# A change to a kernel

A Trainium2 kernel in Tile for eight cores. Each change is traced through the code before it is run; then its result is given, and at the end why.

## The inputs

From the reference program:

~~~python
D_MODEL = 1024
BATCH = 1
SEQ = 512
DEPTH = 1
N_BRANCH = 3
POOL_WINDOWS = (2, 4, 8, 16)
POOL_WIDTH = D_MODEL // 2
POOL_GROUP = POOL_WIDTH // len(POOL_WINDOWS)
CONV_WIDTH = D_MODEL // 2
CONV_K = 3
HEAD_DIM = 64
ATTN_GROUPS = ((128, 1), (512, 4), (2048, 16))
HEADS_PER_GROUP = 4
N_HEADS = HEADS_PER_GROUP * len(ATTN_GROUPS)
ATTN_WIDTH = N_HEADS * HEAD_DIM
ATTN_OUT = HEADS_PER_GROUP * HEAD_DIM
ATTN_BLOCK = 128
D_FF = 4 * D_MODEL
EPS = 1e-6
MASK_VALUE = -1e30
OFF_POOL = 0
OFF_CONV_B = OFF_POOL + POOL_WIDTH
OFF_CONV_C = OFF_CONV_B + CONV_WIDTH
OFF_CONV_X = OFF_CONV_C + CONV_WIDTH
OFF_Q = OFF_CONV_X + CONV_WIDTH
OFF_K = OFF_Q + ATTN_WIDTH
OFF_V = OFF_K + ATTN_WIDTH
OFF_GATE = OFF_V + ATTN_WIDTH
IN_COLS = OFF_GATE + N_BRANCH * D_MODEL
kernel_name = "hybrid_pool_conv_dilated_attn_block"
_drawn_inputs = setup_float32
def setup_float32(seed: int = 0) -> dict:
    key = jax.random.key(0)
    ks = jax.random.split(key, 17)
    L, D = DEPTH, D_MODEL
    def nrm(k, shape, fan_in):
        return jax.random.normal(k, shape, jnp.float32) * (fan_in ** -0.5)
    def gain(k, shape):
        return 1.0 + 0.02 * jax.random.normal(k, shape, jnp.float32)
    return {
        "x": jax.random.normal(ks[0], (BATCH, SEQ, D), jnp.float32),
        "norm_mix": gain(ks[1], (L, D)),
        "w_in": nrm(ks[2], (L, D, IN_COLS), D),
        "b_gate": 0.01 * jax.random.normal(ks[3], (L, N_BRANCH * D), jnp.float32),
        "pool_mix": nrm(ks[4], (L, len(POOL_WINDOWS), POOL_GROUP, POOL_GROUP), POOL_GROUP),
        "pool_scale": gain(ks[5], (L, POOL_WIDTH)),
        "conv_w": nrm(ks[6], (L, CONV_K, CONV_WIDTH), CONV_K),
        "q_gain": gain(ks[7], (L, HEAD_DIM)),
        "k_gain": gain(ks[8], (L, HEAD_DIM)),
        "w_pool_up": nrm(ks[9], (L, POOL_WIDTH, D), POOL_WIDTH),
        "w_conv_out": nrm(ks[10], (L, CONV_WIDTH, D), CONV_WIDTH),
        "w_attn_up": nrm(ks[11], (L, ATTN_OUT, D), ATTN_OUT),
        "w_o": nrm(ks[12], (L, D, D), D),
        "norm_mlp": gain(ks[13], (L, D)),
        "w_ff1": nrm(ks[14], (L, D, D_FF), D),
        "w_ff2": nrm(ks[15], (L, D_FF, D), D_FF),
    }
def setup_float32(seed=0):
    import zlib
    import numpy as np
    out = dict(_drawn_inputs(seed))
    spreads = {}
    factors = {'norm_mix': 2.752,
     'b_gate': 21.853,
     'pool_scale': 28.255,
     'q_gain': 30.061,
     'k_gain': 30.652,
     'norm_mlp': 12.317}
    for name, (base, spread) in spreads.items():
        noise = np.random.default_rng([zlib.crc32(name.encode()), seed]).standard_normal(out[name].shape)
        drawn = base * np.exp(spread * noise) if base else spread * noise
        out[name] = __import__('jax').numpy.asarray(drawn.astype(out[name].dtype))
    for name, factor in factors.items():
        out[name] = (out[name] * factor).astype(out[name].dtype)
    return out
def setup_inputs():
    return {k: jnp.asarray(v).astype(jnp.bfloat16) for k, v in setup_float32(0).items()}
~~~

## The kernel

This version passes the check below.

~~~python
import ml_dtypes
import numpy as np
import concourse.bass as bass
from concourse import mybir
BF = mybir.dt.bfloat16
F32 = mybir.dt.float32
F16 = mybir.dt.float16
ALU = mybir.AluOpType
AF = mybir.ActivationFunctionType
AX = mybir.AxisListType
ET = mybir.EngineType
GROUPS = [list(range(8))]
ALL = ("core_a", "core_b", "hbm")
NEG = -1e30
EPS = 1e-6
def input_shard_spec():
    return {
        "conv_w": (None, None, ALL),
        "w_pool_up": (None, None, ALL),
        "w_conv_out": (None, None, ALL),
        "w_attn_up": (None, None, ALL),
        "w_o": (None, None, ALL),
        "w_ff1": (None, None, ALL),
        "w_ff2": (None, None, ALL),
    }
def _constants():
    bf = ml_dtypes.bfloat16
    ident = np.eye(128, dtype=np.float32)
    l = np.arange(128)
    dl = l[:, None] - l[None, :]
    def m0(drho):
        rel = 4 * dl + drho
        return np.where((rel >= 0) & (rel <= 128), 0.0, NEG)
    m1 = np.where(dl >= 0, 0.0, NEG)
    m2 = np.where((dl >= 0) & (dl % 4 == 0), 0.0, NEG)
    msk = np.zeros((2, 128, 2, 6, 128))
    for p in range(2):
        for r in range(2):
            for k in range(2):
                msk[p, :, r, k] = m0(r - k)
                msk[p, :, r, 2 + k] = m0(2 * p - 2 * (1 - p) + r - k)
            msk[p, :, r, 4] = m1
            msk[p, :, r, 5] = m2
    band = np.zeros((4, 128, 288), np.float32)
    for g in range(4):
        w = 2 ** (g + 1)
        s = np.arange(128)[:, None]
        t = np.arange(144)[None, :]
        inw = (t - s >= 0) & (t - s < w)
        first = inw / np.minimum(t + 1, w)
        rest = inw / w
        d = (t == s) * 1.0
        band[g, :, :144] = first - d
        band[g, :, 144:] = rest - d
    return ident.astype(bf), msk.reshape(2, 128, 1536).astype(bf), band.astype(bf)
def kernel(tc, ins, outs):
    nc = tc.nc
    out = outs[0]
    c_id, c_msk, c_band = (nc.inline_tensor(a, name=f"const{i}") for i, a in enumerate(_constants()))
    with (
        tc.sbuf_pool(name="w", bufs=1) as wp,
        tc.sbuf_pool(name="work", bufs=2) as sp,
        tc.psum_pool(name="mm", bufs=4) as pm,
        tc.psum_pool(name="tp", bufs=2) as pt,
        tc.psum_pool(name="sc", bufs=1) as ps,
    ):
        manual = tc.manual_schedule(engines={ET.PE, ET.Activation, ET.DVE, ET.Pool, ET.SP})
        manual.__enter__()
        ident = wp.tile([128, 128], BF, name="ident")
        nc.scalar.dma_start(out=ident[:], in_=c_id[:, :])
        vnm = wp.tile([8, 128], BF, name="vnm")
        nc.gpsimd.dma_start(out=vnm[:], in_=ins["norm_mix"][0].rearrange("(a p) -> a p", p=128))
        warm = wp.tile([128, 512], BF, name="warm")
        nc.vector.memset(warm[:], 0.0)
        epst = wp.tile([128, 1], F32, name="epst")
        nc.vector.memset(epst[:], EPS)
        scr = wp.tile([128, 1], F32, name="scr")
        nc.scalar.activation(scr[:], epst[:], AF.Sqrt)
        xr = ins["x"][0].rearrange("(l rho) d -> rho l d", rho=4)
        x_t = {}
        for r in range(2):
            for p in range(2):
                x_t[r, p] = wp.tile([128, 1024], BF, name=f"x{r}{p}")
                nc.sync.dma_start(out=x_t[r, p][:], in_=xr[2 * p + r])
        pid = nc.sync.partition_id()
        wiq = ins["w_in"][0].rearrange("(a p) n -> p a n", p=128)
        j = pid // 2
        par = pid % 2
        wq = wp.tile([128, 8, 9, 64], BF, name="wq")
        wcb = wp.tile([128, 8, 2, 64], BF, name="wcb")
        wxp = wp.tile([128, 8, 2, 64], BF, name="wxp")
        def head(base, g, slot):
            off = base + g * 256 + j * 64
            nc.sync.dma_start(out=wq[:, :, slot, :], in_=wiq[:, :, bass.ds(off, 64)])
        for base, g, slot in (
            (2816, 0, 0), (2816, 1, 1), (2816, 2, 2), (2048, 0, 3), (2048, 1, 4), (2048, 2, 5),
        ):
            head(base, g, slot)
        msk = wp.tile([128, 2, 768], BF, name="msk")
        nc.sync.dma_start(out=msk[:], in_=c_msk[bass.ds(par, 1)].rearrange("o p (r f) -> (o p) r f", r=2))
        nc.sync.dma_start(out=wxp[:, :, 0, :], in_=wiq[:, :, bass.ds(1536 + pid * 64, 64)])
        nc.sync.dma_start(out=wxp[:, :, 1, :], in_=wiq[:, :, bass.ds(pid * 64, 64)])
        nc.sync.dma_start(out=wcb[:, :, 0, :], in_=wiq[:, :, bass.ds(1024 + pid * 64, 64)])
        nc.sync.dma_start(out=wcb[:, :, 1, :], in_=wiq[:, :, bass.ds(512 + pid * 64, 64)])
        for base, g, slot in ((3584, 0, 6), (3584, 1, 7), (3584, 2, 8)):
            head(base, g, slot)
        band = wp.tile([128, 288], BF, name="band")
        nc.sync.dma_start(out=band[:], in_=c_band[bass.ds(j, 1)].rearrange("o p f -> (o p) f"))
        wg = wp.tile([128, 3, 8, 128], BF, name="wg")
        for e in range(3):
            nc.sync.dma_start(out=wg[:, e], in_=wiq[:, :, bass.ds(4352 + e * 1024 + pid * 128, 128)])
        mix = wp.tile([128, 4, 128], BF, name="mix")
        nc.sync.dma_start(out=mix[:], in_=ins["pool_mix"][0].rearrange("g c d -> c g d"))
        pup = wp.tile([128, 4, 128], BF, name="pup")
        nc.sync.dma_start(out=pup[:], in_=ins["w_pool_up"][0].rearrange("(g p) n -> p g n", p=128))
        wpc = wp.tile([128, 8, 128], BF, name="wpc")
        nc.sync.dma_start(out=wpc[64:128], in_=ins["w_conv_out"][0].rearrange("(a p) n -> p a n", p=64))
        wat = wp.tile([128, 4, 128], BF, name="wat")
        for h in range(2):
            nc.sync.dma_start(out=wat[64 * h : 64 * h + 64], in_=ins["w_attn_up"][0].rearrange("(a p) n -> p a n", p=64))
        wo = wp.tile([128, 8, 128], BF, name="wo")
        nc.sync.dma_start(out=wo[:], in_=ins["w_o"][0].rearrange("(a p) n -> p a n", p=128))
        vec = wp.tile([32, 128], BF, name="vec")
        nc.gpsimd.memset(vec[:], 0.0)
        pid_g = nc.gpsimd.partition_id()
        for h in range(2):
            nc.gpsimd.dma_start(out=vec[26:27, 64 * h : 64 * h + 64], in_=ins["q_gain"][:, :])
            nc.gpsimd.dma_start(out=vec[27:28, 64 * h : 64 * h + 64], in_=ins["k_gain"][:, :])
        nc.gpsimd.dma_start(out=vec[16:20, :], in_=ins["pool_scale"][0].rearrange("(a p) -> a p", p=128))
        nc.gpsimd.dma_start(out=vec[23:26, 0:64], in_=ins["conv_w"][0])
        nmlp = ins["norm_mlp"][0].rearrange("(a p) -> a p", p=128)
        nc.gpsimd.dma_start(out=vec[8:9, :], in_=nmlp[bass.ds(pid_g, 1), :])
        bg = ins["b_gate"][0].rearrange("(e n) -> e n", e=3)
        nc.gpsimd.dma_start(out=vec[20:23, :], in_=bg[:, bass.ds(pid_g * 128, 128)])
        pid_v = nc.vector.partition_id()
        par_v = pid_v % 2
        pid_a = nc.scalar.partition_id()
        par_a = pid_a % 2
        ones = wp.tile([128, 1], BF, name="ones")
        nc.vector.memset(ones[:], 1.0)
        ident2 = wp.tile([128, 128], BF, name="ident2")
        nc.vector.tensor_scalar(ident2[:], ident[:], 2.0, None, ALU.mult)
        idh = wp.tile([128, 128], F16, name="idh")
        nc.vector.tensor_copy(idh[:], ident[:])
        ue = wp.tile([64, 6, 128], BF, name="ue")
        nc.vector.memset(ue[:, 0:2, 0:1], 0.0)
        w1 = [wp.tile([128, 8, 256], BF, name=f"w1{h}") for h in range(2)]
        w1s = ins["w_ff1"][0].rearrange("(a p) n -> p a n", p=128)
        nc.sync.dma_start(out=w1[0][:], in_=w1s[:, :, 0:256])
        w2 = [wp.tile([128, 8, 2, 128], BF, name=f"w2{h}") for h in range(2)]
        w2s = ins["w_ff2"][0].rearrange("(r h p a) n -> h p r (a n)", r=8, h=2, a=2)
        def late(dst, src, mark):
            nc.gpsimd.memset(mark, 0.0)
            nc.sync.dma_start(out=dst, in_=src)
        pcs = wp.tile([128, 2, 2, 128], BF, name="pcs")
        pca = [wp.tile([128, 8, 256], BF, name=f"pca{r}") for r in range(2)]
        ys = [wp.tile([128, 128], BF, name=f"ys{r}") for r in range(2)]
        ya = [wp.tile([128, 8, 128], BF, name=f"ya{r}") for r in range(2)]
        ms = [wp.tile([128, 256], BF, name=f"ms{r}") for r in range(2)]
        ma = [wp.tile([128, 8, 256], BF, name=f"ma{r}") for r in range(2)]
        x1s = [wp.tile([128, 256], BF, name=f"x1s{r}") for r in range(2)]
        x1g = [wp.tile([128, 256], BF, name=f"x1g{r}") for r in range(2)]
        x1a = [wp.tile([128, 8, 256], BF, name=f"x1a{r}") for r in range(2)]
        sss = [wp.tile([128, 2], F32, name=f"sss{r}") for r in range(2)]
        ssa = [wp.tile([128, 8, 2], F32, name=f"ssa{r}") for r in range(2)]
        hid = [[wp.tile([128, 256], BF, name=f"hid{r}{m}") for m in range(4)] for r in range(2)]
        hida = [[wp.tile([128, 8, 256], BF, name=f"hida{r}{m}") for m in range(4)] for r in range(2)]
        fin = [wp.tile([128, 128], BF, name=f"fin{t}") for t in range(4)]
        fo = [wp.tile([128, 8, 128], BF, name=f"fo{t}") for t in range(4)]
        x1t = [wp.tile([128, 2, 128], BF, name=f"x1t{r}") for r in range(2)]
        shared = [*pca, *ya, *ma, *x1a, *ssa, *sum(hida, []), *fo]
        with tc.collective(replica_groups=GROUPS, shared_outs=[t[:] for t in shared], sems=27) as cc:
            sems = iter(cc.sems)
            def send(dst, src, **kw):
                s = next(sems)
                n = cc.remote_dma_broadcast_einops(dst, src, remote_sem=s, **kw)
                cc.wait_inc(s, n, acquire=[dst])
            AG = dict(repeat="R p f -> S p R f")
            mm = nc.tensor.matmul
            wps0 = pm.tile([128, 512], F32, name="wps0", tag="mm")
            def keep_warm(n, cols=256):
                for i in range(n):
                    mm(wps0[:, 0:cols], lhsT=warm[:, 0:128], rhs=warm[:, 0:cols], start=True, stop=True, skip_group_check=True)
            keep_warm(6, 512)
            vnp = pt.tile([128, 8], BF, name="vnp", tag="tp")
            nc.tensor.transpose(vnp[:], vnm[:], ident[0:8, 0:8])
            gmix = wp.tile([128, 8], F32, name="gmix")
            nc.vector.tensor_copy(gmix[:], vnp[:])
            hT = [wp.tile([128, 8, 2, 128], BF, name=f"hT{r}") for r in range(2)]
            ss4 = wp.tile([128, 2, 2], F32, name="ss4")
            for r in range(2):
                for p in range(2):
                    x = x_t[r, p]
                    sq = sp.tile([128, 1024], BF, name="sq")
                    nc.scalar.activation(sq[:], x[:], AF.Square, accum_out=ss4[:, p, r : r + 1])
            for r in range(2):
                for p in range(2):
                    x = x_t[r, p]
                    n = 8 if r == 0 else 6
                    tp = pt.tile([128, 8, 128], BF, name="tp", tag="tp")
                    tpb = tp if n == 8 else pm.tile([128, 8, 128], BF, name="tpb", tag="mm")
                    for k in range(8):
                        nc.tensor.transpose((tp if k < n else tpb)[:, k, :], x[:, 128 * k : 128 * k + 128], ident[:])
                    if r + p:
                        keep_warm(2)
                    slot = bass.ds(par_v if p == 0 else 1 - par_v, 1)
                    nc.vector.tensor_tensor(
                        hT[r][:, 0:n, slot, :].rearrange("p k o f -> p k (o f)"), tp[:, 0:n], gmix[:, 0:n].unsqueeze(2).to_broadcast([128, n, 128]), ALU.mult
                    )
                    slot = bass.ds(par_a if p == 0 else 1 - par_a, 1)
                    for k in range(n, 8):
                        nc.scalar.activation(hT[r][:, k, slot, :].rearrange("p o f -> p (o f)"), tpb[:, k], AF.Copy, scale=gmix[:, k : k + 1])
            pid_t = nc.tensor.partition_id()
            ms4 = wp.tile([128, 4], F32, name="ms4")
            nc.vector.tensor_scalar(ms4[:], ss4[:].rearrange("p a b -> p (a b)"), 1.0 / 1024, EPS, ALU.mult, ALU.add)
            rt4 = wp.tile([128, 4], F32, name="rt4")
            ebo = wp.tile([128, 4], F32, name="ebo")
            rxo = wp.tile([128, 4], F32, name="rxo")
            rx4 = wp.tile([128, 4], F32, name="rx4")
            rxh = wp.tile([128, 4], F16, name="rxh")
            for q in range(2):
                off = (par_v if q == 0 else 1 - par_v) * 2
                nc.vector.tensor_scalar(ebo[:, 2 * q : 2 * q + 2], ms4[:, bass.ds(off, 2)], EPS, None, ALU.mult)
            def own(r, k, q):
                return hT[r][:, k, q, :]
            v0 = wp.tile([128, 2, 2, 2, 64], BF, name="v0")
            v12 = wp.tile([128, 2, 2, 2, 64], BF, name="v12")
            ss_t, rn_t = {}, {}
            def rms_sum(key, src, n):
                sq = sp.tile([128, n, 64], F32, name=f"qsq{n}")
                nc.scalar.activation(sq[:], src, AF.Square)
                ss = ss_t[key] = wp.tile([128, n], F32, name=f"ss{key}")
                nc.vector.tensor_reduce(ss[:], sq[:], AX.X, ALU.add)
            def rms_root(key, bias):
                ss = ss_t[key]
                for lo, hi, b in bias:
                    nc.scalar.activation(ss[:, lo:hi], ss[:, lo:hi], AF.Sqrt, bias=ebo[:, b : b + 1], scale=1.0 / 64)
            def rms_scale(key, dst, src, n):
                rn = wp.tile([128, n], F32, name=f"rn{key}")
                nc.vector.reciprocal(rn[:], ss_t[key][:])
                nc.vector.tensor_tensor(dst, src, rn[:].unsqueeze(2).to_broadcast([128, n, 64]), ALU.mult)
            nk = [wp.tile([128, 3, 64], BF, name=f"nk{r}") for r in range(2)]
            nq = [wp.tile([128, 3, 64], BF, name=f"nq{r}") for r in range(2)]
            no = wp.tile([128, 2, 64], BF, name="no")
            kall = wp.tile([128, 6, 128], BF, name="kall")
            qall = [wp.tile([128, 2, 128], BF, name=f"qall{r}") for r in range(2)]
            rxb = wp.tile([128, 512], F32, name="rxb")
            qk = []
            for r in range(2):
                t = pm.tile([128, 3, 64], F32, name="qk", tag="mm")
                for k in range(8):
                    mm(t[:], lhsT=own(r, k, 0), rhs=wq[:, k, 0:3, :], start=k == 0, stop=k == 7)
                qk.append(t)
            rms_sum("k0", qk[0][:], 3)
            rms_root("k0", [(0, 3, 0)])
            rms_sum("k1", qk[1][:], 3)
            rms_scale("k0", nk[0][:], qk[0][:], 3)
            nc.scalar.activation(rt4[:], ms4[:], AF.Sqrt)
            qo = pm.tile([128, 2, 64], F32, name="qo", tag="mm")
            for r in range(2):
                for k in range(8):
                    mm(qo[:, r], lhsT=own(r, k, 1), rhs=wq[:, k, 0, :], start=k == 0 and r == 0, stop=k == 7, skip_group_check=True)
            rms_root("k1", [(0, 3, 1)])
            rms_sum("o", qo[:], 2)
            rms_scale("k1", nk[1][:], qk[1][:], 3)
            nc.vector.reciprocal(rx4[:], rt4[:])
            for q in range(2):
                off = (par_v if q == 0 else 1 - par_v) * 2
                nc.vector.tensor_copy(rxo[:, 2 * q : 2 * q + 2], rx4[:, bass.ds(off, 2)])
            nc.vector.tensor_scalar(rxh[:], rxo[:], 64.0, None, ALU.mult)
            qq = []
            qq2 = ps.tile([128, 1024], F32, name="s")
            for r in range(2):
                t = qq2[:, 512 * r : 512 * r + 192].rearrange("p (a b) -> p a b", b=64)
                for k in range(8):
                    mm(t, lhsT=own(r, k, 0), rhs=wq[:, k, 3:6, :], start=k == 0, stop=k == 7)
                qq.append(t)
            rms_root("o", [(0, 1, 2), (1, 2, 3)])
            rms_sum("q0", qq[0], 3)
            rms_scale("o", no[:], qo[:], 2)
            vps = pt.tile([128, 32], BF, name="vps", tag="tp")
            nc.tensor.transpose(vps[:], vec[:], ident[0:32, 0:32])
            vt = wp.tile([128, 32], F32, name="vt")
            nc.vector.tensor_copy(vt[:], vps[:])
            rms_root("q0", [(0, 3, 0)])
            rms_sum("q1", qq[1], 3)
            gain = wp.tile([128, 1], F32, name="gain")
            nc.vector.scalar_tensor_tensor(gain[:], vt[:, 26:27], 0.125, vt[:, 27:28], ALU.mult, ALU.mult)
            rms_scale("q0", nq[0][:], qq[0], 3)
            rms_root("q1", [(0, 3, 1)])
            def zmm(t, w, rs, ks):
                for k in ks:
                    for i, r in enumerate(rs):
                        mm(
                            t[:, 256 * i : 256 * i + 256], lhsT=w(k), rhs=hT[r][:, k].rearrange("p a b -> p (a b)"),
                            start=k == 0 and i == 0, stop=k == 7 and i == len(rs) - 1, skip_group_check=True,
                        )
            def nat(ap):
                return ap.rearrange("c (l p r) -> c r p l", p=2, r=2)
            def tok(ap):
                return ap.rearrange("c (r p l) -> c r p l", p=2, r=2)
            def flat(ap):
                return ap.rearrange("p a b -> p (a b)")
            wx = lambda k: flat(wxp[:, k])
            wc = lambda k: flat(wcb[:, k])
            def turnq(r):
                tq = pt.tile([128, 2, 128], BF, name="tq", tag="tp")
                nc.tensor.transpose(tq[:, 0], flat(nq[r][:, 0:2]), ident[:])
                nc.tensor.transpose(tq[:, 1], flat(nq[r][:, 1:3]), ident[:])
                nc.scalar.copy(qall[r][:, 0], tq[:, 0])
                nc.scalar.copy(qall[r][64:128, 1], tq[64:128, 1])
            pr, den, pT = {}, {}, {}
            def scores(r):
                s = ps.tile([128, 1024], F32, name="s")
                mm(s[:, 0:512], lhsT=qall[r][0:64, 0, :], rhs=flat(kall[0:64, 0:4]), start=True, stop=True, skip_group_check=True)
                mm(s[:, 512:640], lhsT=qall[r][64:128, 0, :], rhs=kall[64:128, r, :], start=True, stop=False, skip_group_check=True)
                mm(s[:, 640:768], lhsT=qall[r][64:128, 1, :], rhs=kall[64:128, 4 + r, :], start=False, stop=True, skip_group_check=True)
                nm = sp.tile([128, 1], F32, name="nm")
                sn = sp.tile([128, 768], F32, name="sn")
                nc.vector.tensor_tensor_reduce(
                    out=sn[:], in0=s[:, 0:768], in1=msk[:, r], scale=-1.0, scalar=3e38, op0=ALU.add, op1=ALU.min, accum_out=nm[:]
                )
                pr[r] = sp.tile([128, 768], BF, name="pr")
                den[r] = sp.tile([128, 1], F32, name="den")
                nc.scalar.activation(pr[r][:], sn[:], AF.Exp, bias=nm[:], scale=-1.0, accum_out=den[r][:])
            pn = {}
            def scale(r):
                rd = sp.tile([128, 1], F32, name="rd")
                nc.vector.reciprocal(rd[:], den[r][:])
                pn[r] = sp.tile([128, 768], BF, name="pn")
                nc.vector.tensor_scalar(pn[r][:], pr[r][:], rd[:], None, ALU.mult)
            def turn(r):
                tpp = pt.tile([128, 6, 128], BF, name="tpp", tag="tp")
                for i in range(6):
                    nc.tensor.transpose(tpp[:, i, :], pn[r][:, 128 * i : 128 * i + 128], ident[:])
                pT[r] = sp.tile([128, 6, 128], BF, name="pT")
                nc.scalar.copy(pT[r][:], tpp[:])
            def weigh(r):
                yp = pm.tile([128, 128], F32, name="yp", tag="mm")
                vs = [v0[:, 0, 0], v0[:, 0, 1], v0[:, 1, 0], v0[:, 1, 1], v12[:, r, 0], v12[:, r, 1]]
                for i in range(6):
                    mm(yp[:], lhsT=flat(vs[i]), rhs=pT[r][:, i, :], start=i == 0, stop=i == 5)
                nc.scalar.copy(ys[r][:], yp[:])
                send(ya[r][:], ys[r][:], **AG)
            tk = pt.tile([128, 6, 128], BF, name="tk", tag="tp")
            for r in range(2):
                nc.tensor.transpose(tk[:, r], nk[r][:, 0:2].rearrange("p a b -> p (a b)"), ident[:])
                nc.tensor.transpose(tk[:, 4 + r], nk[r][:, 1:3].rearrange("p a b -> p (a b)"), ident[:])
            rxp = pm.tile([128, 512], F32, name="rxp", tag="mm")
            for r in range(2):
                for p in range(2):
                    c = 256 * r + 128 * p
                    mm(rxp[:, c : c + 128], lhsT=rxh[:, 2 * p + r : 2 * p + r + 1].to_broadcast([128, 128]), rhs=idh[:],
                       start=r + p == 0, stop=r + p == 2, skip_group_check=True)
            nc.scalar.activation(rxb[:], rxp[:], AF.Copy, scale=1.0 / 64)
            for r in range(2):
                nc.tensor.transpose(tk[0:64, 2 + r], no[:, r], ident[:])
            nc.vector.tensor_scalar(kall[:, 0:2], tk[:, 0:2], gain[:], None, ALU.mult)
            nc.vector.tensor_scalar(kall[0:64, 2:4], tk[0:64, 2:4], gain[0:64], None, ALU.mult)
            nc.vector.tensor_scalar(kall[64:128, 4:6], tk[64:128, 4:6], gain[64:128], None, ALU.mult)
            rms_scale("q1", nq[1][:], qq[1], 3)
            zxp = pm.tile([128, 512], F32, name="z", tag="mm")
            zmm(zxp, wx, (0, 1), range(0, 3))
            turnq(0)
            nc.scalar.activation(scr[:], epst[:], AF.Exp)
            zmm(zxp, wx, (0, 1), range(3, 5))
            scores(0)
            zmm(zxp, wx, (0, 1), range(5, 7))
            turnq(1)
            zmm(zxp, wx, (0, 1), range(7, 8))
            vp = (par_v, 1 - par_v)
            up = wp.tile([64, 512], BF, name="up")
            for q in range(2):
                nc.vector.tensor_tensor(
                    nat(up[:])[:, :, bass.ds(vp[q], 1)].rearrange("c r o l -> c r (o l)"), tok(zxp[64:128])[:, :, q], tok(rxb[64:128])[:, :, q], ALU.mult
                )
            scale(0)
            xs = wp.tile([64, 512], BF, name="xs")
            nc.vector.tensor_tensor(xs[:], zxp[0:64], rxb[0:64], ALU.mult)
            zcb = pm.tile([128, 512], F32, name="z", tag="mm")
            zmm(zcb, wc, (0, 1), range(0, 5))
            scores(1)
            turn(0)
            zmm(zcb, wc, (0, 1), range(5, 8))
            cbn = wp.tile([128, 512], BF, name="cbn")
            nc.vector.tensor_tensor(cbn[:], zcb[:], rxb[:], ALU.mult)
            for q in range(2):
                nc.vector.tensor_tensor(ue[:, bass.ds(vp[q] * 2 + 2, 2)], tok(cbn[0:64])[:, :, q], tok(xs[:])[:, :, q], ALU.mult)
            nc.vector.tensor_copy(ue[:, 0:2, 1:128], ue[:, 4:6, 0:127])
            tu = pt.tile([128, 4, 64], BF, name="tu", tag="tp")
            for i in range(4):
                nc.tensor.transpose(tu[:, i, :], up[:, 128 * i : 128 * i + 128], ident[0:64, 0:64])
            ut = wp.tile([128, 4, 64], BF, name="ut")
            nc.scalar.copy(ut[:], tu[:])
            for r in range(2):
                b = pm.tile([128, 3, 64], F32, name="qv", tag="mm")
                for k in range(8):
                    mm(b[:], lhsT=own(r, k, 0), rhs=wq[:, k, 6:9, :], start=k == 0, stop=k == 7)
                nc.scalar.activation(v12[:, r], b[:, 1:3].unsqueeze(2).to_broadcast([128, 2, 2, 64]), AF.Copy, scale=rxo[:, r : r + 1])
                nc.scalar.activation(v0[:, 0, r], b[:, 0].unsqueeze(1).to_broadcast([128, 2, 64]), AF.Copy, scale=rxo[:, r : r + 1])
            o = pm.tile([128, 2, 64], F32, name="qvo", tag="mm")
            for r in range(2):
                for k in range(8):
                    mm(o[:, r], lhsT=own(r, k, 1), rhs=wq[:, k, 6, :], start=k == 0 and r == 0, stop=k == 7 and r == 1, skip_group_check=True)
            for r in range(2):
                nc.scalar.activation(v0[:, 1, r], o[:, r].unsqueeze(1).to_broadcast([128, 2, 64]), AF.Copy, scale=rxo[:, 2 + r : 3 + r])
            cv = wp.tile([64, 3, 4, 128], BF, name="cv")
            for i in range(3):
                nc.vector.tensor_scalar(cv[:, i], ue[:, i : i + 4], vt[0:64, 23 + i : 24 + i], None, ALU.mult)
            pd = pm.tile([64, 512], F32, name="pd", tag="mm")
            for i in range(4):
                n = 144 if i < 3 else 128
                bo = 0 if i == 0 else 144
                mm(
                    pd[:, 128 * i : 128 * i + n], lhsT=ut[:, i, :], rhs=band[:, bo : bo + n],
                    start=i == 0, stop=i == 3, skip_group_check=True,
                )
            for r in range(2):
                nc.scalar.copy(pcs[0:64, r], nat(pd[:])[:, r])
            nc.vector.tensor_tensor(cv[:, 1], cv[:, 1], cv[:, 0], ALU.add)
            nc.vector.tensor_tensor(cv[:, 2], cv[:, 2], cv[:, 1], ALU.add)
            for q in range(2):
                nc.vector.tensor_tensor(
                    pcs[64:128, :, bass.ds(vp[q], 1)].rearrange("c r o l -> c r (o l)"), cv[:, 2, bass.ds(vp[q] * 2, 2)], tok(cbn[64:128])[:, :, q], ALU.mult
                )
            pus = wp.tile([128, 4, 128], BF, name="pus")
            nc.gpsimd.tensor_tensor(pus[:], pup[:], vt[:, 16:20].unsqueeze(2).to_broadcast([128, 4, 128]), ALU.mult)
            for r in range(2):
                send(pca[r][:], pcs[:, r].rearrange("c p l -> c (p l)"), **AG)
            weigh(0)
            late(w1[1][:], w1s[:, :, 256:512], w1[1][0:1, 0, 0:1])
            late(w2[0][:].rearrange("p r a n -> p r (a n)"), w2s[0], w2[0][0:1, 0, 0, 0:1])
            bgh = wp.tile([128, 3], F32, name="bgh")
            nc.vector.tensor_scalar(bgh[:], vt[:, 20:23], 0.5, None, ALU.mult)
            ghalf = wp.tile([128, 1], F32, name="ghalf")
            nc.vector.tensor_scalar(ghalf[:], vt[:, 8:9], 0.5, None, ALU.mult)
            tg = {}
            def gate(r, e):
                z = pm.tile([128, 256], F32, name="zg", tag="mm")
                zmm(z, lambda k: wg[:, e, k], (r,), range(8))
                zn = sp.tile([128, 256], F32, name="zn")
                for q in range(2):
                    nc.vector.tensor_tensor(
                        zn[:, bass.ds(vp[q] * 128, 128)], z[:, 128 * q : 128 * q + 128], rxb[:, 256 * r + 128 * q : 256 * r + 128 * q + 128], ALU.mult
                    )
                tg[r, e] = sp.tile([128, 256], BF, name=f"tg{e}")
                nc.scalar.activation(tg[r, e][:], zn[:], AF.Tanh, bias=bgh[:, e : e + 1], scale=0.5)
            gate(0, 0)
            tm = pt.tile([128, 4, 128], BF, name="tm", tag="tp")
            for g in range(4):
                nc.tensor.transpose(tm[:, g, :], mix[:, g, :], ident[:])
            mT = wp.tile([128, 4, 128], BF, name="mT")
            nc.scalar.copy(mT[:], tm[:])
            scale(1)
            gate(0, 1)
            for h in range(2):
                wps = pm.tile([64, 4, 128], F32, name="wps", tag="mm")
                for i in range(4):
                    R = 4 * h + i
                    mm(
                        wps[:, i, :], lhsT=mT[:, R // 2, 64 * (R % 2) : 64 * (R % 2) + 64], rhs=pus[:, R // 2, :], start=i == 0, stop=i == 3, skip_group_check=True
                    )
                nc.scalar.copy(wpc[0:64, 4 * h : 4 * h + 4], wps[:])
            gate(0, 2)
            def branches(r):
                za = [pm.tile([128, 128], F32, name="za", tag="mm") for p in range(2)]
                for i in range(4):
                    for p in range(2):
                        mm(za[p][:], lhsT=wat[64 * p : 64 * p + 64, i, :], rhs=ya[r][64 * p : 64 * p + 64, 2 * i + p, :], start=i == 0, stop=i == 3)
                mat = []
                for p in range(2):
                    mat.append(sp.tile([128, 128], BF, name=f"mat{p}"))
                    nc.vector.scalar_tensor_tensor(mat[p][:], tg[r, 2][:, 128 * p : 128 * p + 128], 1.0, za[p][:], ALU.add, ALU.mult)
                for p in range(2):
                    c = slice(128 * p, 128 * p + 128)
                    zp = pm.tile([128, 128], F32, name="zp", tag="mm")
                    zc = pm.tile([128, 128], F32, name="zc", tag="mm")
                    for R in range(8):
                        mm(zp[:], lhsT=wpc[0:64, R, :], rhs=pca[r][0:64, R, c], start=R == 0, stop=R == 7)
                        mm(zc[:], lhsT=wpc[64:128, R, :], rhs=pca[r][64:128, R, c], start=R == 0, stop=R == 7)
                    mp = sp.tile([128, 128], BF, name="mp")
                    mc = sp.tile([128, 128], BF, name="mc")
                    mpa = sp.tile([128, 128], BF, name="mpa")
                    nc.vector.scalar_tensor_tensor(mp[:], tg[r, 0][:, c], 1.0, zp[:], ALU.add, ALU.mult)
                    nc.vector.scalar_tensor_tensor(mc[:], tg[r, 1][:, c], 1.0, zc[:], ALU.add, ALU.mult)
                    nc.vector.tensor_tensor(mpa[:], mp[:], mat[p][:], ALU.add)
                    nc.vector.tensor_tensor(ms[r][:, c], mc[:], mpa[:], ALU.add)
                    send(ma[r][:, :, c], ms[r][:, c], **AG)
            zo_t = {}
            def residual(r):
                zs = ps.tile([128, 1024], F32, name="s")
                zo_t[r] = [zs[:, 512 * p : 512 * p + 128] for p in range(2)]
                for p in range(2):
                    mm(zo_t[r][p], lhsT=x_t[r, p][:, bass.ds(pid_t * 128, 128)], rhs=ident2[:], start=True, stop=False, skip_group_check=True)
            def outproj(r):
                for p in range(2):
                    c = slice(128 * p, 128 * p + 128)
                    zo = zo_t[r][p]
                    for R in range(8):
                        mm(zo, lhsT=wo[:, R, :], rhs=ma[r][:, R, c], start=False, stop=R == 7, skip_group_check=True)
                    nc.scalar.activation(x1g[r][:, c], zo, AF.Copy, scale=ghalf[:])
                    send(x1a[r][:, :, c], x1g[r][:, c], **AG)
                    nc.vector.tensor_scalar(x1s[r][:, c], zo, 0.5, None, ALU.mult)
            sqx = wp.tile([128, 512], BF, name="sqx")
            def squares(r):
                nc.vector.tensor_tensor(sqx[:, 256 * r : 256 * r + 256], x1s[r][:], x1s[r][:], ALU.mult)
            def owncols(r):
                tx = pt.tile([128, 2, 128], BF, name="tx", tag="tp")
                for p in range(2):
                    nc.tensor.transpose(tx[:, p, :], x1s[r][:, 128 * p : 128 * p + 128], ident[:])
                nc.scalar.copy(x1t[r][:], tx[:])
            branches(0)
            turn(1)
            gate(1, 0)
            weigh(1)
            late(w2[1][:].rearrange("p r a n -> p r (a n)"), w2s[1], w2[1][0:1, 0, 0, 0:1])
            gate(1, 1)
            gate(1, 2)
            residual(0)
            outproj(0)
            branches(1)
            squares(0)
            residual(1)
            owncols(0)
            r2 = wp.tile([128, 4], F32, name="r2")
            def ff1(r, m):
                f = pm.tile([128, 256], F32, name="f", tag="mm")
                for R in range(8):
                    mm(f[:], lhsT=w1[m // 2][:, R, m % 2 :: 2], rhs=x1a[r][:, R, :], start=R == 0, stop=R == 7)
                rl = sp.tile([128, 256], BF, name="rl")
                nc.scalar.activation(rl[:], f[:], AF.Relu)
                nc.vector.tensor_tensor(hid[r][m][:], rl[:], rl[:], ALU.mult)
            def spread(r, m):
                send(hida[r][m][:], hid[r][m][:], **AG)
            def rowsums(r):
                pss = pt.tile([128, 2], F32, name="pss", tag="tp")
                for p in range(2):
                    c = 256 * r + 128 * p
                    mm(pss[:, p : p + 1], lhsT=sqx[:, c : c + 128], rhs=ones[:], start=p == 0, stop=p == 1, skip_group_check=True)
                nc.vector.tensor_copy(sss[r][:], pss[:])
                send(ssa[r][:], sss[r][:], **AG)
            def rowscale(r):
                ssr = wp.tile([128, 2], F32, name=f"ssr{r}")
                nc.vector.tensor_reduce(ssr[:], ssa[r][:].rearrange("p a b -> p b a"), AX.X, ALU.add)
                nc.vector.tensor_scalar(ssr[:], ssr[:], 1.0 / 1024, EPS, ALU.mult, ALU.add)
                nc.vector.reciprocal(r2[:, 2 * r : 2 * r + 2], ssr[:])
            def ff2(t, n=1):
                r, p = t // 2, t % 2
                w = 128 // n
                for h in range(n):
                    c = slice(w * h, w * h + w)
                    f2 = pm.tile([128, w], F32, name="f2", tag="mm")
                    for m in range(4):
                        for R in range(8):
                            mm(f2[:], lhsT=hida[r][m][:, R, 128 * p : 128 * p + 128], rhs=w2[m // 2][:, R, m % 2, c], start=m + R == 0, stop=m + R == 10)
                    nc.vector.scalar_tensor_tensor(fin[t][:, c], f2[:], r2[:, t : t + 1], x1t[r][:, p, c], ALU.mult, ALU.add)
                    send(fo[t][:, :, c], fin[t][:, c], **AG)
            def store(t, eng=nc.sync):
                r, p = t // 2, t % 2
                orow = out[0].rearrange("(l rho) d -> rho l d", rho=4)[2 * p + r]
                eng.dma_start(out=orow, in_=fo[t][:].rearrange("p a b -> p (a b)"))
            ff1(0, 0)
            spread(0, 0)
            rowsums(0)
            ff1(0, 1)
            ff1(0, 2)
            outproj(1)
            spread(0, 1)
            squares(1)
            spread(0, 2)
            ff1(0, 3)
            spread(0, 3)
            rowscale(0)
            owncols(1)
            rowsums(1)
            for m in range(4):
                ff1(1, m)
                spread(1, m)
            rowscale(1)
            ff2(0)
            ff2(1)
            store(0)
            ff2(2)
            store(1)
            ff2(3, 2)
            store(2, nc.gpsimd)
            store(3)
        manual.__exit__(None, None, None)
~~~

## The check

Each version is built for the chip and then run in the instruction-level simulator with its race detector on. The run must end, and the outputs must be finite and agree with the reference within bounds. A version can fail by a data race, a semaphore race, a deadlock, NaN or inf, wrong values, a read of memory that it has not written, or a refusal by the build. The simulator fills memory that was never written with NaN and refuses most reads of bytes that still belong to an earlier tile. Tile gives a tile its slot at its first write; tiles of one tag take their slots in the order in which the code first writes them, while other ready work may be reordered; a deadlock over slots is found when the kernel is built.

## Change 1, to the kernel above

~~~diff
--- before.py
+++ after.py
@@ -407,6 +407,11 @@
             cv = wp.tile([64, 3, 4, 128], BF, name="cv")
             for i in range(3):
                 nc.vector.tensor_scalar(cv[:, i], ue[:, i : i + 4], vt[0:64, 23 + i : 24 + i], None, ALU.mult)
+            tm = pt.tile([128, 4, 128], BF, name="tm", tag="tp")
+            for g in range(4):
+                nc.tensor.transpose(tm[:, g, :], mix[:, g, :], ident[:])
+            mT = wp.tile([128, 4, 128], BF, name="mT")
+            nc.scalar.copy(mT[:], tm[:])
             pd = pm.tile([64, 512], F32, name="pd", tag="mm")
             for i in range(4):
                 n = 144 if i < 3 else 128
@@ -425,11 +430,6 @@
                 )
             pus = wp.tile([128, 4, 128], BF, name="pus")
             nc.gpsimd.tensor_tensor(pus[:], pup[:], vt[:, 16:20].unsqueeze(2).to_broadcast([128, 4, 128]), ALU.mult)
-            for r in range(2):
-                send(pca[r][:], pcs[:, r].rearrange("c p l -> c (p l)"), **AG)
-            weigh(0)
-            late(w1[1][:], w1s[:, :, 256:512], w1[1][0:1, 0, 0:1])
-            late(w2[0][:].rearrange("p r a n -> p r (a n)"), w2s[0], w2[0][0:1, 0, 0, 0:1])
             bgh = wp.tile([128, 3], F32, name="bgh")
             nc.vector.tensor_scalar(bgh[:], vt[:, 20:23], 0.5, None, ALU.mult)
             ghalf = wp.tile([128, 1], F32, name="ghalf")
@@ -445,14 +445,16 @@
                     )
                 tg[r, e] = sp.tile([128, 256], BF, name=f"tg{e}")
                 nc.scalar.activation(tg[r, e][:], zn[:], AF.Tanh, bias=bgh[:, e : e + 1], scale=0.5)
+            def spread_pc(r):
+                send(pca[r][:], pcs[:, r].rearrange("c p l -> c (p l)"), **AG)
+            spread_pc(0)
+            gate(0, 2)
+            scale(1)
+            weigh(0)
+            spread_pc(1)
+            late(w1[1][:], w1s[:, :, 256:512], w1[1][0:1, 0, 0:1])
+            late(w2[0][:].rearrange("p r a n -> p r (a n)"), w2s[0], w2[0][0:1, 0, 0, 0:1])
             gate(0, 0)
-            tm = pt.tile([128, 4, 128], BF, name="tm", tag="tp")
-            for g in range(4):
-                nc.tensor.transpose(tm[:, g, :], mix[:, g, :], ident[:])
-            mT = wp.tile([128, 4, 128], BF, name="mT")
-            nc.scalar.copy(mT[:], tm[:])
-            scale(1)
-            gate(0, 1)
             for h in range(2):
                 wps = pm.tile([64, 4, 128], F32, name="wps", tag="mm")
                 for i in range(4):
@@ -461,7 +463,7 @@
                         wps[:, i, :], lhsT=mT[:, R // 2, 64 * (R % 2) : 64 * (R % 2) + 64], rhs=pus[:, R // 2, :], start=i == 0, stop=i == 3, skip_group_check=True
                     )
                 nc.scalar.copy(wpc[0:64, 4 * h : 4 * h + 4], wps[:])
-            gate(0, 2)
+            gate(0, 1)
             def branches(r):
                 za = [pm.tile([128, 128], F32, name="za", tag="mm") for p in range(2)]
                 for i in range(4):
@@ -482,14 +484,13 @@
                     mc = sp.tile([128, 128], BF, name="mc")
                     mpa = sp.tile([128, 128], BF, name="mpa")
                     nc.vector.scalar_tensor_tensor(mp[:], tg[r, 0][:, c], 1.0, zp[:], ALU.add, ALU.mult)
+                    nc.vector.tensor_tensor(mpa[:], mp[:], mat[p][:], ALU.add)
                     nc.vector.scalar_tensor_tensor(mc[:], tg[r, 1][:, c], 1.0, zc[:], ALU.add, ALU.mult)
-                    nc.vector.tensor_tensor(mpa[:], mp[:], mat[p][:], ALU.add)
                     nc.vector.tensor_tensor(ms[r][:, c], mc[:], mpa[:], ALU.add)
                     send(ma[r][:, :, c], ms[r][:, c], **AG)
             zo_t = {}
             def residual(r):
-                zs = ps.tile([128, 1024], F32, name="s")
-                zo_t[r] = [zs[:, 512 * p : 512 * p + 128] for p in range(2)]
+                zo_t[r] = [pt.tile([128, 128], F32, name="zo", tag="tp")[:] for p in range(2)]
                 for p in range(2):
                     mm(zo_t[r][p], lhsT=x_t[r, p][:, bass.ds(pid_t * 128, 128)], rhs=ident2[:], start=True, stop=False, skip_group_check=True)
             def outproj(r):
@@ -511,16 +512,15 @@
                 nc.scalar.copy(x1t[r][:], tx[:])
             branches(0)
             turn(1)
-            gate(1, 0)
+            gate(1, 2)
             weigh(1)
             late(w2[1][:].rearrange("p r a n -> p r (a n)"), w2s[1], w2[1][0:1, 0, 0, 0:1])
+            gate(1, 0)
             gate(1, 1)
-            gate(1, 2)
             residual(0)
             outproj(0)
             branches(1)
             squares(0)
-            residual(1)
             owncols(0)
             r2 = wp.tile([128, 4], F32, name="r2")
             def ff1(r, m):
@@ -562,6 +562,7 @@
             ff1(0, 0)
             spread(0, 0)
             rowsums(0)
+            residual(1)
             ff1(0, 1)
             ff1(0, 2)
             outproj(1)
~~~

### Trace

1. Hunks in order.
   - `tm`/`mT` move ahead of `pd` (tag `tp`).
   - The `pca` sends, `weigh(0)` and two `late` calls leave their old place.
   - `spread_pc` is new. The order becomes `spread_pc(0)`, `gate(0, 2)`, `scale(1)`, `weigh(0)`, `spread_pc(1)`, `late` twice, `gate(0, 0)`, the `wps` loop, `gate(0, 1)`.
   - In `branches`, `mpa` precedes `mc`.
   - `residual` takes two `[128,128]` F32 tiles of `pt`, tag `tp`, in place of the two-bank `s` tile.
   - The row 1 gates are reordered around `weigh(1)`.
   - `residual(1)` moves behind `rowsums(0)`.

2. `tm` early. The transposes read `mix` and `ident`, both loaded by DMAs issued far above. The `tp` sequence is `tk`, `tq`, `tq`, `tpp`(0), `tu`, `tm`. With two slots, `tm` needs `tpp`(0) gone; its only reader is `nc.scalar.copy(pT[r][:], tpp[:])`, already ahead on the ACT queue. `tu` is drained by `nc.scalar.copy(ut[:], tu[:])`, also ahead. `mT` is written before the `wps` matmuls read it.

3. Is a send made before its source exists, or under a changed semaphore? `spread_pc(0)` follows both writes of `pcs`: `nc.scalar.copy(pcs[0:64, r]...` and the `cv` times `cbn` product. `weigh(0)` reads `pT[0]`, `v0`, `v12`, all written above. Every core draws `next(sems)` in the same new order: pca0, ya0, pca1. Count: 2 pca + 2 ya + 4 ma + 4 x1a + 8 hida + 2 ssa + 5 fo (`ff2(3, 2)` sends twice) = 27, equal to `sems=27`. Each send still has its own semaphore, and `acquire=[dst]` names the buffer its consumers read. Where `wait_inc` places its wait is not printed, but no send's source needs a send that comes later.

4. Gates. `gate` reads `bgh` and `rxb`, both written before the first call. `tg0`, `tg1` and `tg2` each have two slots for r = 0 and r = 1, so no third tile is asked for. `zn` rotates over two; its third use waits for an earlier Tanh. `branches(0)` comes after `gate(0, 1)`, so all of `tg[0, *]` exist. `branches(1)` comes after `gate(1, 1)`.

5. `scale(1)` reads `den[1]` and `pr[1]` from `scores(1)`; `pn[1]` is the second `pn` slot, and `turn(1)` reads it later. The `mm` rotation now runs `z`, `yp`, `z`, `wps`, `wps`, `z`, then `za` twice, `zp`, `zc`. Each has its reader placed right after it, and at most four are needed live: two `za` plus `zp` and `zc`. The second `zp` and `zc` replace `za` tiles that the two `mat` operations have drained.

6. `branches` order: `mpa` reads `mp`, written one line above, and `mat[p]`, written before the loop. `mc` is written before `ms`. The same operands reach the same sums.

7. `residual` in `tp`: can two held slots lock the pool? Sequence: `tm`, `tpp`(1), zo(0,0), zo(0,1), `tx`(0), `pss`(0), zo(1,0), zo(1,1), `tx`(1), `pss`(1). zo(0,0) needs `tm` drained and zo(0,1) needs `tpp`(1) drained; both ACT copies are ahead. `outproj(0)` reads both zo tiles before `owncols(0)` asks for `tx`. zo(1,0) waits for the `x1t[0]` copy and zo(1,1) for the `sss[0]` copy; both are issued before `residual(1)`. Between `residual(1)` and `outproj(1)` stand only `ff1(0,1)` and `ff1(0,2)`, whose PSUM tile is `f` in `mm`. `owncols(1)` and `rowsums(1)` come after `outproj(1)`. No cycle.

8. Accumulation: does anything clear the bits while zo waits for `start=False`? The Trainium skill's PSUM page says a `first_mm` matmul clears the bits of its whole bank on the 32-partition quadrants it writes. Each tile pads to a bank, so zo(r,0) and zo(r,1) have separate banks, and the intervening matmuls write `mm` banks. Residual plus eight products adds as intended.

9. Banks: `mm` 4, `tp` 2, `s` 2 (4 KiB), total 8. zo is 512 bytes, under the 2 KiB `tp` slot. The ACT and DVE reads of one zo share a bank, which the language's bank tracking orders.

10. Weighing: the riskiest access is zo(1,*) held in both `tp` slots. It is closed by `outproj(1)` standing before `owncols(1)`, with nothing in `tp` between. No fault was found, so the version should pass.

Verdict before the run: it passes the check (chance of passing: 91 in 100).

### Result

The version passed the check.

## Why change 1 passed

A near version deadlocked:

~~~text
concourse.bass_interp.DeadlockException: Deadlock detected!
Tile tx_934 (needed by I-935, InstMatmult from kernel.py::511) is waiting for a slot of tag 'tp' of pool 'tp' (bufs=2); all of that tag's slots are held by zo_930, zo_931.
If the tiles on a line above must be live at the same time, raise bufs= for their tag or give some of them another tag.
Core 0, ins I-936, InstMatmult from kernel.py::511 deadlocked waiting for instruction I-935, InstMatmult from kernel.py::511 to start in instruction I-936
Core 0, ins I-937, InstTensorCopy from kernel.py::512 deadlocked waiting for instruction I-936, InstMatmult from kernel.py::511 to complete in instruction I-937
[cut]
~~~

From that version to this one:

~~~diff
--- before.py
+++ after.py
@@ -522,5 +522,4 @@
             branches(1)
             squares(0)
-            residual(1)
             owncols(0)
             r2 = wp.tile([128, 4], F32, name="r2")
@@ -564,4 +563,5 @@
             spread(0, 0)
             rowsums(0)
+            residual(1)
             ff1(0, 1)
             ff1(0, 2)
~~~

The easiest place to break is tag `tp`, whose two slots both go to `zo` tiles in `residual`. Those tiles stay held until `outproj` adds its `start=False` products and ACT and DVE read them. Any `tp` tile first written between `residual(r)` and `outproj(r)` needs a slot that comes free only after the later `outproj` matmuls and the reads behind them.

This version puts `residual(1)` after `rowsums(0)`. Only `ff1(0, 1)` and `ff1(0, 2)` then precede `outproj(1)`, and their `f` is in `mm`. `tx` of `owncols(0)` and `pss` of `rowsums(0)` come before, and `owncols(1)` comes after. Row 0 has `outproj(0)` directly behind `residual(0)`.

The near version called `residual(1)` before `owncols(0)`. Its message names the holders, `zo_930` and `zo_931`, and the waiter, `tx_934`, needed by the PE instruction `I-935`. `outproj(1)` stands behind that transpose in PE order, so no slot comes free. The build found the cycle, so no program reached a chip. The rule comes from the message and the code: `bufs=2`, all slots held.

In the passing kernel `residual(1)` also stood before `owncols(0)`. The fault was absent because `zs` used the separate pool `ps`, tag `s`.

The trace in hindsight. Step 7 decided it. It listed the `tp` tiles in order and found only two `ff1` calls between `residual(1)` and `outproj(1)`; the near version's message confirms that this placement matters. The recount agrees: 27 sends against `sems=27`, 4 + 2 + 2 = 8 banks, 512 bytes per `zo`. Step 3 rested on the unprinted `wait_inc`. Here it only declares a coming count and holds no engine; later accesses to the `acquire=` buffers wait. The build settles the slot order, and the simulator pass settles the reordered sends for the simulator; the chip was not run.

To carry over. When an accumulator that stays open across other calls moves into a shared PSUM tag, list every tile of that tag first written between its opening matmul and its last reader, and compare the held tiles with `bufs`.
